# A change to a kernel

A Trainium2 kernel in raw Bass. Each change is traced through the code before it is run; then its result is given, and at the end why.

## The inputs

From the reference program:

~~~python
D_MODEL = 1024
BATCH = 1
SEQ = 512
DEPTH = 2
GRID_W = 64
CTX_LEN = 256
EPS = 1e-6
CONV_DIM = 512
CONV_WIDTH = 31
MLSTM_HEADS = 4
MLSTM_QK = 64
MLSTM_V = 128
MLSTM_CHUNK = 64
AB_SIZES = (CONV_DIM, CONV_DIM, MLSTM_HEADS * MLSTM_QK, MLSTM_HEADS * MLSTM_QK,
            MLSTM_HEADS * MLSTM_V, MLSTM_HEADS * MLSTM_V, 4 * MLSTM_HEADS)
AB_IN = sum(AB_SIZES)
AB_OUT = CONV_DIM + MLSTM_HEADS * MLSTM_V
MLA_HEADS = 16
MLA_Q_LORA = 512
MLA_KV_LORA = 256
MLA_NOPE = 64
MLA_ROPE = 32
MLA_V = 64
MLA_QK = MLA_NOPE + MLA_ROPE
MLA_IN = MLA_Q_LORA + MLA_KV_LORA + MLA_ROPE
ROPE_BASE = 10000.0
ATTN_BLOCK = 128
FFN_DIM = 2816
FFN_CONV_WIDTH = 3
DA_HEADS = 4
DA_HEAD_DIM = 64
DA_V_DIM = 2 * DA_HEAD_DIM
DA_QK = 2 * DA_HEADS * DA_HEAD_DIM
DA_WIDTH = DA_HEADS * DA_V_DIM
DIL_GROUPS = ((128, 1), (512, 4), (2048, 16))
DB_HEADS = 8
DB_HEAD_DIM = 64
DB_WIDTH = DB_HEADS * DB_HEAD_DIM
N_BRANCH = 2
FFN_HIDDEN = -(-8 * D_MODEL // (3 * 256)) * 256
Q_BLOCK = 128
def setup_inputs(seed=0):
    out = dict(first_inputs(seed))
    for name, value in second_inputs(seed + 1).items():
        if name != "x":
            out[name + "_2"] = value
    return out
def setup_inputs(seed=0):
    import zlib
    import numpy as np
    out = dict(_drawn_inputs(seed))
    spreads = {}
    factors = {'ab_ln_b': 4.162,
     'mla_q_norm': 8.0,
     'mla_q_gain': 8.0,
     'mla_k_gain': 8.0,
     'ffn_conv_b': 4.343}
    for name, (base, spread) in spreads.items():
        noise = np.random.default_rng([zlib.crc32(name.encode()), seed]).standard_normal(out[name].shape)
        drawn = base * np.exp(spread * noise) if base else spread * noise
        out[name] = jnp.asarray(drawn.astype(out[name].dtype))
    for name, factor in factors.items():
        out[name] = (out[name] * factor).astype(out[name].dtype)
    return out
~~~

## The kernel

This version passes the check below. Parts that the changes do not touch are left out, as marked.

~~~python
from contextlib import ExitStack
import concourse.bass as bass
import numpy as np
from concourse import mybir
F32 = mybir.dt.float32
F32R = mybir.dt.float32r
ACT = mybir.ActivationFunctionType
ALU = mybir.AluOpType
AX_X = mybir.AxisListType.X
P = 128
D = 1024
KD = D // P
T, C = 512, 256
# ... lines 14 to 22 left out
HEADS_A, NOPE, ROPE = 16, 64, 32
# ... lines 24 to 94 left out
def program(nc, stream, ada, xT, cT, cond, lam, pcol, cmat, trope, brope, bmask, out):
    with ExitStack() as ctx:
# ... lines 97 to 124 left out
        pB2 = ctx.enter_context(nc.psum_tensor("pB2", [P, 512], F32))
        bank = [pB[:, 0:512], pB[:, 512:1024], pB2[:, :]]
# ... lines 127 to 216 left out
        def pe_chunk(pe, g, src, width, n, kts=KD, between=None):
# ... lines 218 to 225 left out
        def pe_first_chunks(pe, g, count, ready, src, width, n, kts=KD):
# ... lines 227 to 249 left out
        def act_square(act, name, kt, src, n, ready=None):
# ... lines 251 to 283 left out
        def act_norm(act, name, src, n, width, src_ready=None, shift=None, dst=None, dst_free=None, eps=EPS, tile_ready=None, squares=True):
# ... lines 285 to 319 left out
        def dve_norm(dve, name, src, n, width, gain, shift=None, dst=None):
# ... lines 321 to 433 left out
        def pe_out(pe, g0, src, width, n, kts=KD, ready=None):
# ... lines 435 to 1154 left out
                last = dve.scalar_tensor_tensor(pk, half_of("S", m)[:, a * P:b * P], QK_M ** -0.5, pk, ALU.mult, ALU.mult)
# ... lines 1156 to 1241 left out
                    for t in range(NTOK[s] // P):
                        o = k % 2 * 512 + t * P
                        last = pe.transpose(pT[:, o:o + P], vfeat[k % 2][:, t * P:(t + 1) * P], ident)
                    last.then_inc(vm_turned, 1)
                if s == 1:
                    pe_gates(pe, i)
        def act_glu(act, s):
            n = NTOK[s]
            act.wait_ge(nlo_ready, norm_done("mix_ctx"))
            for j in range(CT):
                g = G_GLU[s] + 2 * j
                act_hi_part(act, g + 2)
                act.wait_ge(chunk_done, done(g))
                if s * CT + j >= 3:
                    gp = g - 6 if j >= 3 else G_GLU[0] + 2 * (CT + j - 3)
                    act.wait_ge(*ev(gp + 1))
                act.activation(sig_g[(s * CT + j) % 3][:, 0:n], bank[g % SLOTS][:, 0:n], ACT.Sigmoid).then_inc(evac[g % SLOTS], 1)
                act_hi_part(act, g + 3)
        def dve_glu(dve, s):
            n = NTOK[s]
            for j in range(CT):
                g = G_GLU[s] + 2 * j
                if s:
                    dve_taps(dve, 0, j, j + 1)
                dve.wait_ge(*ev(g))
                dve.wait_ge(chunk_done, done(g + 1))
                dve.tensor_tensor(up[s][:, j, PADW:PADW + n], bank[(g + 1) % SLOTS][:, 0:n], sig_g[(s * CT + j) % 3][:, 0:n], ALU.mult
                                  ).then_inc(evac[(g + 1) % SLOTS], 1)
        def act_qkvo(act, s):
            n, c0 = NTOK[s], SEQ0[s]
            for i in range(13):
                g = G_QKVO[s] + i
                act_hi_part(act, g + 2)
                act.wait_ge(chunk_done, done(g))
                b = bank[g % SLOTS][:, 0:n]
                if i == 0:
                    act.activation(grow[:, c0:c0 + n], b[0:40, :], ACT.Identity, bias=col("gate_row", 0, slice(0, 40))).then_inc(evac[g % SLOTS], 1)
                elif i < 5:
                    act.activation((qm if i < 3 else km)[:, (i - 1) % 2, c0:c0 + n], b, ACT.Copy).then_inc(evac[g % SLOTS], 1)
                elif i < 9:
                    if s * HEADS_M + i >= 7:
                        act.wait_ge(vm_turned, s * HEADS_M + i - 6)
                    act.activation(vfeat[(i - 5) % 2][:, 0:n], b, ACT.Copy).then_inc(evac[g % SLOTS], 1)
                else:
                    act.activation(sig_o[:, i - 9, c0:c0 + n], b, ACT.Sigmoid).then_inc(evac[g % SLOTS], 1)
                if 5 < i <= 9:
                    h, k = i - 6, s * HEADS_M + i - 6
                    act.wait_ge(vm_turned, k + 1)
                    act.activation(vm[:, c0 // P:(c0 + n) // P, h * (V_M + 1):h * (V_M + 1) + V_M],
                                   pT[:, k % 2 * 512:k % 2 * 512 + n].rearrange("p (a b) -> p a b", b=P), ACT.Copy).then_inc(vm_copied, 1)
                if s == 1 and i == 2:
                    act_gates(act)
        PAIRS_A, UNITS = HEADS_A // 2, HEADS_A * TB
        th = [view(0, 6, T), None]
        th_low = [th[0][:, 0:3, :], flat(attT)[:, 0:3 * T].rearrange("p (a b) -> p a b", b=T)]
        th_high = [th[0][:, 3:6, :], flat(xc)[:, 0:3 * T].rearrange("p (a b) -> p a b", b=T)]
        o_row = view(3584, T)
        qraw = [view(4096, T), under[:, 0, 7 * T:8 * T]]
        kraw = [view(4608, TC), hsum[:, :, :].rearrange("p a b -> p (a b)")]
        qf, kf = view(5376, 4, T), view(7424, 4, TC)
        va = view(10496, 6, 4 * 64)
        hsq_q = [under[:, 2 + b, 6 * T:7 * T] for b in range(2)]
        hsq_l = [under[:, 2 + b, 7 * T:8 * T] for b in range(2)]
        hsq_c = [view(3072 + b * C, C) for b in range(2)]
        hrt_ql, hrt_c = flat(attA)[:, 0:2 * T], flat(xc)[:, 3 * T:4 * T]
        amx, anm, asum, ars = small[:, 128:132], small[:, 132:136], small[:, 144:160], small[:, 160:176]
        q_src = (h_hi[:, 2 * TC:], h_lo[:, 2 * TC:])
        score = (pS, pB)
        turn_bank = (bank[2], pO[:, :])
        SCALE_A = QK_A ** -0.5
        a_s, a_m, a_e, a_t, a_ca, a_cd = sem("a_s"), sem("a_m"), sem("a_e"), sem("a_t"), sem("a_ca"), sem("a_cd")
        q_proj, q_sq, q_raw, q_step, q_sum, q_ln = (sem("q_proj"), sem("q_sq"), sem("q_raw"), sem("q_step"), sem("q_sum"), sem("q_ln"))
        k_proj, k_sq, k_raw, k_sum, k_ln = sem("k_proj"), sem("k_sq"), sem("k_raw"), sem("k_sum"), sem("k_ln")
        c_proj, c_sq, c_raw, c_sum, c_ln, c_rs = sem("c_proj"), sem("c_sq"), sem("c_raw"), sem("c_sum"), sem("c_ln"), sem("c_rs")
        qk_rs, head_ready, va_proj, va_copied = sem("qk_rs"), sem("head_ready"), sem("va_proj"), sem("va_copied")
        av_done, av_scaled, rows_ready, rows_done, rows_copied = (sem("av_done"), sem("av_scaled"), sem("rows_ready"), sem("rows_done"),
                                                                  sem("rows_copied"))
        kr_sq, kr_step, max_ready, scores_seen = sem("kr_sq"), sem("kr_step"), sem("max_ready"), sem("scores_seen")
        def turns_beside(p):
            a, b, g = 2 * p + 2, 2 * p + 3, p // 2
# ... lines 1322 to 1334 stand in the diff
                TURNS_A += _row
        TURNS_A += [("AV", PAIRS_A - 1), ("R", PAIRS_A - 1)]
        def g_query(n):
            return G_HEADS + 3 * (n // 4) + 2 * (n % 4 // 2)
        def g_keys(n):
            return G_HEADS + 3 * (n // 4) + 1
        def bank_of(turn):
            return turn_bank[TURNS_A.index(turn) % 2]
        def pe_bank_free(pe, turn):
            i = TURNS_A.index(turn) - 2
            if i < 0:
# ... lines 1346 to 1356 stand in the diff
                pe.wait_ge(k_ln, n + 1)
            elif what == "SC":
                pe.wait_ge(c_ln, n + 1)
            elif what == "V":
                pe.wait_ge(va_copied, n + 1)
            elif what == "AV":
                pe.wait_ge(av_scaled, n + 1)
            else:
                pe.wait_ge(rows_copied, n + 1)
        def pe_chunk_used(pe, g):
            pe.sem_inc(chunk_done, 1)
            if g < G_MLAOUT - SLOTS or g % SLOTS != 2:
                pe.sem_inc(evac[g % SLOTS], 1)
        def pe_turn(pe, turn):
            what, n = turn
            dst = bank_of(turn)
            pe_bank_free(pe, turn)
            o96 = ones[0:QK_A, 0:QK_A]
            if what == "Q":
                g = g_query(n)
                pe_wait_chunk(pe, g)
                last = pe_three(pe, dst, [(wt(g % SLOTS, n % 2 * 4 + kt), rows(*q_src, T, kt, 0, T)) for kt in range(4)])
                last.then_inc(q_proj, 1)
                if n % 2:
                    pe.wait_ge(q_proj, n + 1)
                    pe_chunk_used(pe, g)
            elif what == "K":
                g = g_keys(n)
                pe_wait_chunk(pe, g)
                pe_three(pe, dst, [(wt(g % SLOTS, n % 4 * 2 + kt), rows(h_hi, h_lo, TC, kt, C, TC)) for kt in range(2)]).then_inc(k_proj, 1)
            elif what == "C":
                g = g_keys(2 * n)
                for e in range(2):
                    last = pe_three(pe, dst[:, e * C:(e + 1) * C],
                                    [(wt(g % SLOTS, (2 * n + e) % 4 * 2 + kt), rows(h_hi, h_lo, TC, kt, 0, C)) for kt in range(2)])
                last.then_inc(c_proj, 1)
            elif what == "V":
                g = g_keys(4 * (n // 3))
                wv = [w_[:, g % SLOTS, :].rearrange("p (e k c) -> p k e c", e=4, k=2) for w_ in (w_hi, w_lo)]
                for t in (n % 3 * 2, n % 3 * 2 + 1):
                    last = pe_three(pe, dst[:, t % 2 * 256:t % 2 * 256 + 256].rearrange("p (e c) -> p e c", e=4),
                                    [(rows(h_hi, h_lo, TC, kt, t * P, (t + 1) * P), tuple(w_[:, kt, :, 64:128] for w_ in wv)) for kt in range(2)])
                last.then_inc(va_proj, 1)
                if n % 3 == 2:
                    pe.wait_ge(va_proj, n + 1)
                    pe_chunk_used(pe, g)
            elif what == "SQ":
                pe.wait_ge(q_sq, n + 1)
                pe.matmul(dst[0:QK_A, :], o96, hsq_q[n % 2][0:QK_A, :], start=True, stop=True).then_inc(q_sum, 1)
            elif what == "SK":
                pe.wait_ge(k_sq, n + 1)
                pe.matmul(dst[0:QK_A, :], o96, hsq_l[n % 2][0:QK_A, :], start=True, stop=True).then_inc(k_sum, 1)
            elif what == "SC":
                pe.wait_ge(c_sq, n + 1)
                for e in range(2):
                    last = pe.matmul(dst[0:QK_A, e * C:(e + 1) * C], o96, hsq_c[e][0:QK_A, :], start=True, stop=True)
                last.then_inc(c_sum, 1)
            elif what == "AV":
                pe.wait_ge(a_ca, 8 * n + 8)
                pe.wait_ge(a_cd, 8 * n + 8)
                pe.wait_ge(va_copied, 3 * (n // 2) + 3)
                for kt in range(6):
                    for e in range(2):
                        h = (2 * n + e) % 4
                        src = th_low[e][:, kt, :] if kt < 3 else th_high[e][:, kt - 3, :]
                        last = pe.matmul(dst[64 * e:64 * e + 64, :], va[:, kt, h * 64:h * 64 + 64], src, start=(kt == 0), stop=(kt == 5))
                last.then_inc(av_done, 1)
            else:
                pe.wait_ge(rows_ready, n + 1)
                for t in range(TB):
                    for e in range(2):
                        c = (8 * n + e * TB + t) % 16
                        last = pe.matmul(dst[64 * e:64 * e + 64, t * P:(t + 1) * P], ars[:, c:c + 1].to_broadcast([P, 64]), ident,
                                         start=True, stop=True)
                last.then_inc(rows_done, 1)
        def pe_unit_scores(pe, u):
            n, t = u // TB, u % TB
            if u >= 2:
                pe.wait_ge(a_e, u - 1)
            pe.wait_ge(head_ready, n + 1)
            lhs = qf[0:QK_A, n % 4, t * P:(t + 1) * P]
            pe.matmul(score[u % 2][:, 0:512], lhs, kf[0:QK_A, n % 4, 0:512], start=True, stop=True)
            pe.matmul(score[u % 2][:, 512:TC], lhs, kf[0:QK_A, n % 4, 512:TC], start=True, stop=True).then_inc(a_s, 1)
        def pe_unit_turn(pe, u):
            pe.wait_ge(a_e, u + 1)
            pe.wait_ge(a_ca, u)
            pe.wait_ge(a_cd, u)
            for k in range(6):
                o = k * P if k < 3 else 512 + (k - 3) * P
                last = pe.transpose(pT[:, o:o + P], attP[:, u % 2, k * P:(k + 1) * P], ident)
            last.then_inc(a_t, 1)
        def pe_mla_heads(pe):
            pe.wait_ge(nlo_ready, norm_done("ckv_lat"))
            for turn in FIRST_TURNS:
                if turn == ("SQ", 1):
                    pe_unit_scores(pe, 0)
# ... lines 1453 to 1458 stand in the diff
                for s, beside in enumerate(turns_beside(p)):
                    u = 8 * p + s
                    pe_unit_turn(pe, u)
                    for turn in beside[:-1]:
                        pe_turn(pe, turn)
                    if u + 2 < UNITS:
                        pe_unit_scores(pe, u + 2)
                    for turn in beside[-1:]:
                        pe_turn(pe, turn)
            pe_turn(pe, ("AV", PAIRS_A - 1))
            pe_turn(pe, ("R", PAIRS_A - 1))
            pe.wait_ge(a_e, UNITS)
            pe.wait_ge(rows_done, PAIRS_A)
            pe.sem_inc(o_turned, KD)
        def act_unit_exp(act, u):
            act.wait_ge(a_m, u + 1)
            if u >= 2:
                act.wait_ge(a_t, u - 1)
            if u >= 16:
                act.wait_ge(rows_ready, u // 8 - 1)
            act.activation(attP[:, u % 2, :], score[u % 2][:, 0:TC], ACT.Exp, bias=anm[:, u % 4:u % 4 + 1], scale=SCALE_A,
                           accum_out=asum[:, u % 16:u % 16 + 1]).then_inc(a_e, 1)
        def act_unit_copy(act, u):
            p, e, t = u // 8, u // TB % 2, u % TB
            act.wait_ge(a_t, u + 1)
            act.wait_ge(av_done, p)
            act.activation(th_low[e][:, :, t * P:(t + 1) * P], pT[:, 0:3 * P].rearrange("p (a b) -> p a b", b=P), ACT.Copy).then_inc(a_ca, 1)
        def act_turn(act, turn):
            what, n = turn
# ... lines 1488 to 1504 stand in the diff
                last.then_inc(c_sq, 1)
            elif what == "SQ":
                act.wait_ge(q_sum, n + 1)
                act.wait_ge(head_ready, n)
                act.activation(hrt_ql[0:QK_A, 0:T], src[0:QK_A, :], ACT.Ln, **w).then_inc(q_ln, 1)
            elif what == "SK":
                act.wait_ge(k_sum, n + 1)
                act.wait_ge(head_ready, n)
                act.activation(hrt_ql[0:QK_A, T:2 * T], src[0:QK_A, :], ACT.Ln, **w).then_inc(k_ln, 1)
                act.wait_ge(q_ln, n + 1)
                act.wait_ge(k_ln, n + 1)
                act.activation(hrt_ql[0:QK_A, :], hrt_ql[0:QK_A, :], ACT.Exp, scale=-0.5).then_inc(qk_rs, 1)
            elif what == "SC":
                act.wait_ge(c_sum, n + 1)
                act.wait_ge(head_ready, 2 * n)
                act.activation(hrt_c[0:QK_A, :], src[0:QK_A, :], ACT.Ln, **w).then_inc(c_ln, 1)
                act.wait_ge(c_ln, n + 1)
                act.activation(hrt_c[0:QK_A, :], hrt_c[0:QK_A, :], ACT.Exp, scale=-0.5).then_inc(c_rs, 1)
            elif what == "V":
                act.wait_ge(va_proj, n + 1)
                act.wait_ge(av_done, n // 3 * 2)
                t = n % 3 * 2
                act.activation(va[:, t:t + 2, :], src.rearrange("p (a b) -> p a b", a=2), ACT.Copy).then_inc(va_copied, 1)
            else:
                act.wait_ge(rows_done, n + 1)
                act.wait_ge(o_lo, n)
                act.activation(o_row, src, ACT.Copy).then_inc(rows_copied, 1)
        def act_pair_high(act, p):
            act.wait_ge(av_scaled, p + 1)
            act.activation(b_hi[:, p * T:(p + 1) * T], o_row, ACT.Copy).then_inc(o_hi, 1)
        def act_mla_heads(act):
            for b in range(2):
                act.activation(hsq_l[b][NOPE:QK_A, :], kraw[0][NOPE:QK_A, C:TC], ACT.Square)
                last = act.activation(hsq_c[b][NOPE:QK_A, :], kraw[0][NOPE:QK_A, 0:C], ACT.Square)
            last.then_inc(kr_sq, 1)
            act_hi_part(act, G_HEADS + 2)
            for turn in FIRST_TURNS:
                if turn == ("SQ", 1):
                    act_unit_exp(act, 0)
                    act_unit_exp(act, 1)
# ... lines 1545 to 1550 stand in the diff
                    u = 8 * p + s
                    act_unit_copy(act, u)
                    for turn in beside[:-1]:
                        act_turn(act, turn)
                    if u + 2 < UNITS:
                        act_unit_exp(act, u + 2)
                    for turn in beside[-1:]:
                        act_turn(act, turn)
                    if s == 1 and p:
                        act_pair_high(act, p - 1)
                    g = G_HEADS + 3 * (p // 2)
                    if p + 1 < PAIRS_A and p % 2 and s == 4:
                        act_hi_part(act, g + 6)
                    if p % 2 == 0 and s in (4, 6):
                        act_hi_part(act, g + (4 if s == 4 else 5))
            act_turn(act, ("R", PAIRS_A - 1))
            act_pair_high(act, PAIRS_A - 1)
        def dve_unit_max(dve, u):
            p = u % 4
            dve.wait_ge(a_s, u + 1)
            dve.tensor_reduce(amx[:, p:p + 1], score[u % 2][:, 0:TC], AX_X, ALU.max).then_inc(max_ready, 1)
            dve.wait_ge(max_ready, u + 1)
            dve.tensor_scalar(anm[:, p:p + 1], amx[:, p:p + 1], -SCALE_A, None, ALU.mult).then_inc(a_m, 1)
        def dve_unit_copy(dve, u):
            p, e, t = u // 8, u // TB % 2, u % TB
            dve.wait_ge(a_t, u + 1)
            dve.wait_ge(av_done, p)
            dve.tensor_copy(th_high[e][:, :, t * P:(t + 1) * P], pT[:, 512:512 + 3 * P].rearrange("p (a b) -> p a b", b=P)).then_inc(a_cd, 1)
# ... lines 1579 to 1592 stand in the diff
                dve.tensor_tensor(qraw[b][r, :], qraw[b][r, :], cosm[r, :], ALU.mult).then_inc(q_step, 1)
# ... lines 1594 to 1605 stand in the diff
                last.then_inc(c_raw, 1)
        def dve_head(dve, n):
            b = n % 2
            dve.wait_ge(q_step, 2 * n + 2)
            dve.wait_ge(k_raw, n + 1)
            dve.wait_ge(c_raw, n // 2 + 1)
            dve.wait_ge(qk_rs, n + 1)
            dve.wait_ge(c_rs, n // 2 + 1)
            if n >= 4:
                dve.wait_ge(a_s, TB * (n - 3))
            dve.tensor_tensor(qf[0:QK_A, n % 4, :], qraw[b][0:QK_A, :], hrt_ql[0:QK_A, 0:T], ALU.mult)
            dve.tensor_tensor(kf[0:QK_A, n % 4, C:TC], kraw[b][0:QK_A, C:TC], hrt_ql[0:QK_A, T:2 * T], ALU.mult)
            dve.tensor_tensor(kf[0:QK_A, n % 4, 0:C], kraw[b][0:QK_A, 0:C], hrt_c[0:QK_A, b * C:(b + 1) * C], ALU.mult).then_inc(head_ready, 1)
        def dve_pair_rows(dve, p):
            dve.wait_ge(a_e, 8 * p + 8)
            dve.wait_ge(rows_done, max(p - 1, 0))
            o = p % 2 * 8
            dve.reciprocal(ars[:, o:o + 8], asum[:, o:o + 8]).then_inc(rows_ready, 1)
        def dve_pair_scale(dve, p):
            dve.wait_ge(av_done, p + 1)
            dve.wait_ge(rows_copied, p + 1)
            dve.tensor_tensor(o_row, bank_of(("AV", p)), o_row, ALU.mult).then_inc(av_scaled, 1)
        def dve_pair_low(dve, p):
            dve.wait_ge(o_hi, p + 1)
            o = slice(p * T, (p + 1) * T)
            dve.tensor_tensor(b_lo[:, o], o_row, b_hi[:, o].bitcast(F32), ALU.subtract).then_inc(o_lo, 1)
        def dve_mla_heads(dve):
            r, r2 = slice(NOPE, QK_A), slice(QK_A, P)
            dve.wait_ge(kr_sq, 1)
            kr = kraw[0]
            dve.tensor_scalar(kr[NOPE:P, :], kr[NOPE:P, :], col("k_gain", 0, slice(NOPE, P)), None, ALU.mult).then_inc(kr_step, 1)
            dve.wait_ge(kr_step, 1)
            dve.tensor_tensor(mt1[r, :], kr[r2, C:TC], sinm[r2, :], ALU.mult)
            dve.tensor_tensor(kr[r, C:TC], kr[r, C:TC], cosm[r, :], ALU.mult).then_inc(kr_step, 1)
            dve.wait_ge(kr_step, 2)
            dve.tensor_tensor(kr[r, C:TC], kr[r, C:TC], mt1[r, :], ALU.add).then_inc(kr_step, 1)
            dve.wait_ge(kr_step, 3)
            dve.tensor_copy(kraw[1][r, :], kr[r, :]).then_inc(kr_step, 1)
            dve.wait_ge(kr_step, 4)
            for turn in FIRST_TURNS:
                if turn == ("SQ", 1):
# ... lines 1647 to 1671 stand in the diff
                        dve_head(dve, 2 * p + 3)
            dve_pair_scale(dve, PAIRS_A - 1)
            dve.wait_ge(av_scaled, PAIRS_A)
            dve.sem_inc(evac[2], 1)
            dve_pair_low(dve, PAIRS_A - 1)
        def pe_mla_in(pe):
            pe_first_chunks(pe, G_MLA[0], 2, normed("mla_lat"), H, T, T)
            pe_norm(pe, "mla_ctx", C)
            items(pe, 5, SLOTS, lambda m: pe_chunk(pe, m + G_MLA[0], H, T, T), 2)
            pe.wait_ge(nlo_ready, norm_done("mla_ctx"))
            items(pe, 3, SLOTS, lambda m: pe_chunk(pe, m + G_MLA[1], B, C, C))
        def act_mla_in(act):
            r = slice(NOPE, P)
            dsts = [cq[:, j, :] for j in range(4)] + [ckv[:, j, C:TC] for j in range(2)] + [kraw[0][r, C:TC]]
            for g0, n, ds_ in ((G_MLA[0], T, dsts), (G_MLA[1], C, [ckv[:, j, 0:C] for j in range(2)] + [kraw[0][r, 0:C]])):
                for j, dst in enumerate(ds_):
                    if j or g0 != G_MLA[0]:
                        act_hi_part(act, g0 + j + 2)
                    act.wait_ge(chunk_done, done(g0 + j))
                    rows_ = r if j == len(ds_) - 1 else slice(0, P)
                    act.activation(dst, bank[(g0 + j) % SLOTS][rows_, 0:n], ACT.Copy).then_inc(evac[(g0 + j) % SLOTS], 1)
        def dve_permute(dve):
            for kt in range(KD):
                dve.wait_ge(perm_a, kt + 1)
                dve.tensor_copy(x[:, kt, :], nt[:, kt % 3, :]).then_inc(perm_b, 1)
        def act_permute(act):
            act.wait_ge(*ev(g_ffn_end(1)))
            for kt in range(KD):
                if kt >= 3:
                    act.wait_ge(perm_b, kt - 2)
                act.activation(nt[:, kt % 3, :].rearrange("p (q j t) -> p q j t", q=TB, j=4),
                               x[:, kt, :].rearrange("p (q t j) -> p q j t", q=TB, j=4), ACT.Copy).then_inc(perm_a, 1)
        TURNS = 8
        PAIRS = TURNS * TB
        CHUNK = 3 * KD
        EARLY = 4
        def diff(u):
            return u % 2 == 0
        def slot(u):
            return u // 2 + (0 if diff(u) else HEADS_D)
        def diff_no(l, u):
            return l * HEADS_D + u // 2
        def finish_at(u):
            return 2 if diff(u) else 1
        def late(u):
            return diff(u) and u > 0
        def turn_chunks(u):
            return 12 * (u // 2) + (0 if diff(u) else 3), 3 if diff(u) else 9
        PAIR_CHUNKS = 3 * HEADS_D + 9 * 4
        TURN_OF = [u for u in range(TURNS) for _ in range(turn_chunks(u)[1])]
        def kind(k):
            u = TURN_OF[k]
            first, n = turn_chunks(u)
            j = k - first
            return ("v", j - 2 * n // 3) if j >= 2 * n // 3 else ("qk"[j % 2], j // 2)
        ROPE_NO = [sum(kind(c)[0] != "v" for c in range(k)) for k in range(PAIR_CHUNKS)]
        V_NO = [sum(kind(c)[0] == "v" for c in range(k)) for k in range(PAIR_CHUNKS)]
        N_ROPES, N_VS = 32, 16
        def turn_start(u):
            at = turn_chunks(u)[0] + turn_chunks(u)[1] if u < TURNS else PAIR_CHUNKS + EARLY - 1
            return at * CHUNK
        def parts(u, t):
            a, n = turn_start(u), turn_start(u + 1) - turn_start(u)
            a, n = a + n * t // TB, n * (t + 1) // TB - n * t // TB
            return a, a + n // 3, a + 2 * n // 3, a + n
        def ends(a, b):
            return range(a // CHUNK, b // CHUNK)
        def in_part(u, t, part):
            if t < 0:
                u, t = u - 1, TB - 1
            if u < 0:
                return ends(2 * CHUNK, turn_start(0)) if part == 2 else range(0)
            p = parts(u, t)
            return ends(p[part], p[part + 1])
        def values_in(chunks):
            return [k for k in chunks if k < PAIR_CHUNKS and kind(k)[0] == "v"]
        def ropes_in(chunks):
            return [k for k in chunks if k < PAIR_CHUNKS and kind(k)[0] != "v"]
        def halves(c):
            return slice(c * 64, c * 64 + 64)
# ... lines 1752 to 2591 left out
~~~

## The check

Each version is built for the chip and then run in the instruction-level simulator with its race detector on. The run must end, and the outputs must be finite and agree with the reference within bounds. A version can fail by a data race, a semaphore race, a deadlock, NaN or inf, wrong values, a read of memory that it has not written, or a refusal by the build. The simulator fills memory that was never written with NaN and refuses most reads of bytes that still belong to an earlier tile.

## Change 1, to the kernel above

~~~diff
--- before.py
+++ after.py
@@ -1322,13 +1322,16 @@
             if p + 1 == PAIRS_A:
                 return [[] for _ in range(8)]
             if p % 2:
-                return [[("Q", a)], [("K", a), ("C", p + 1)], [("SQ", a), ("SK", a)], [("SC", p + 1), ("Q", b)], [("K", b)], [("SQ", b)],
+                return [[("K", a)], [("C", p + 1)], [("SQ", a), ("SK", a)], [("SC", p + 1), ("Q", b)], [("K", b)], [("SQ", b)],
                         [("SK", b)], []]
-            return [[("Q", a)], [("K", a), ("C", p + 1)], [("K", b), ("V", 3 * g)], [("V", 3 * g + 1), ("V", 3 * g + 2)],
-                    [("SQ", a), ("SK", a), ("SC", p + 1)], [("Q", b)], [("SQ", b), ("SK", b)], []]
+            return [[("K", a)], [("C", p + 1), ("K", b)], [("V", 3 * g), ("V", 3 * g + 1)], [("SQ", a), ("SK", a)],
+                    [("V", 3 * g + 2), ("SC", p + 1)], [("Q", b)], [("SQ", b), ("SK", b)], []]
+        def turn_ahead(p):
+            return [("Q", 2 * p + 2)] if p + 1 < PAIRS_A else []
         FIRST_TURNS = [("Q", 0), ("K", 0), ("C", 0), ("SQ", 0), ("SK", 0), ("SC", 0), ("Q", 1), ("K", 1), ("SQ", 1), ("SK", 1)]
         TURNS_A = list(FIRST_TURNS)
         for _p in range(PAIRS_A):
+            TURNS_A += turn_ahead(_p)
             if _p:
                 TURNS_A += [("AV", _p - 1), ("R", _p - 1)]
             for _row in turns_beside(_p):
@@ -1346,11 +1349,11 @@
                 return
             what, n = TURNS_A[i]
             if what == "Q":
-                pe.wait_ge(q_raw, n + 1)
+                pe.wait_ge(q_sq, n + 1)
             elif what == "K":
-                pe.wait_ge(k_raw, n + 1)
+                pe.wait_ge(k_sq, n + 1)
             elif what == "C":
-                pe.wait_ge(c_raw, n + 1)
+                pe.wait_ge(c_sq, n + 1)
             elif what == "SQ":
                 pe.wait_ge(q_ln, n + 1)
             elif what == "SK":
@@ -1453,6 +1456,8 @@
                     pe_unit_scores(pe, 1)
                 pe_turn(pe, turn)
             for p in range(PAIRS_A):
+                for turn in turn_ahead(p):
+                    pe_turn(pe, turn)
                 if p:
                     pe_turn(pe, ("AV", p - 1))
                     pe_turn(pe, ("R", p - 1))
@@ -1488,17 +1493,17 @@
             src = bank_of(turn)
             w = dict(bias=EPS, scale=1.0 / QK_A)
             if what == "Q":
-                act.wait_ge(q_proj, n + 1)
+                act.wait_ge(q_raw, n + 1)
                 if n >= 2:
                     act.wait_ge(q_sum, n - 1)
                 act.activation(hsq_q[n % 2][0:QK_A, :], src[0:QK_A, :], ACT.Square).then_inc(q_sq, 1)
             elif what == "K":
-                act.wait_ge(k_proj, n + 1)
+                act.wait_ge(k_raw, n + 1)
                 if n >= 2:
                     act.wait_ge(k_sum, n - 1)
                 act.activation(hsq_l[n % 2][0:NOPE, :], src[0:NOPE, :], ACT.Square).then_inc(k_sq, 1)
             elif what == "C":
-                act.wait_ge(c_proj, n + 1)
+                act.wait_ge(c_raw, n + 1)
                 act.wait_ge(c_sum, n)
                 for e in range(2):
                     last = act.activation(hsq_c[e][0:NOPE, :], src[0:NOPE, e * C:(e + 1) * C], ACT.Square)
@@ -1545,6 +1550,8 @@
                 act_turn(act, turn)
             act_hi_part(act, G_HEADS + 3)
             for p in range(PAIRS_A):
+                for turn in turn_ahead(p):
+                    act_turn(act, turn)
                 if p:
                     act_turn(act, ("R", p - 1))
                 for s, beside in enumerate(turns_beside(p)):
@@ -1579,14 +1586,15 @@
         def dve_turn(dve, turn):
             what, n = turn
             b = n % 2
-            src = bank_of(turn)
             r, r2 = slice(NOPE, QK_A), slice(QK_A, P)
             kg = col("k_gain", 0, slice(0, NOPE))
+            src = None if what == "rotary" else bank_of(turn)
             if what == "Q":
-                dve.wait_ge(q_sq, n + 1)
+                dve.wait_ge(q_proj, n + 1)
                 if n >= 2:
                     dve.wait_ge(head_ready, n - 1)
                 dve.tensor_scalar(qraw[b], src, col("q_gain"), None, ALU.mult).then_inc(q_raw, 1)
+            elif what == "rotary":
                 dve.wait_ge(q_raw, n + 1)
                 dve.wait_ge(q_step, 2 * n)
                 dve.tensor_tensor(mt1[r, :], qraw[b][r2, :], sinm[r2, :], ALU.mult)
@@ -1594,12 +1602,12 @@
                 dve.wait_ge(q_step, 2 * n + 1)
                 dve.tensor_tensor(qraw[b][r, :], qraw[b][r, :], mt1[r, :], ALU.add).then_inc(q_step, 1)
             elif what == "K":
-                dve.wait_ge(k_sq, n + 1)
+                dve.wait_ge(k_proj, n + 1)
                 if n >= 2:
                     dve.wait_ge(head_ready, n - 1)
                 dve.tensor_scalar(kraw[b][0:NOPE, C:TC], src[0:NOPE, :], kg, None, ALU.mult).then_inc(k_raw, 1)
             elif what == "C":
-                dve.wait_ge(c_sq, n + 1)
+                dve.wait_ge(c_proj, n + 1)
                 dve.wait_ge(head_ready, 2 * n)
                 for e in range(2):
                     last = dve.tensor_scalar(kraw[e][0:NOPE, 0:C], src[0:NOPE, e * C:(e + 1) * C], kg, None, ALU.mult)
@@ -1647,25 +1655,34 @@
                     dve_unit_max(dve, 0)
                     dve_unit_max(dve, 1)
                 dve_turn(dve, turn)
+                if turn[0] == "Q":
+                    dve_turn(dve, ("rotary", turn[1]))
                 if turn == ("SC", 0):
                     dve_head(dve, 0)
             dve_head(dve, 1)
             for p in range(PAIRS_A):
+                for turn in turn_ahead(p):
+                    dve_turn(dve, turn)
                 if p:
                     dve_pair_scale(dve, p - 1)
                 for s, beside in enumerate(turns_beside(p)):
                     u = 8 * p + s
                     dve_unit_copy(dve, u)
-                    if s == (4 if p % 2 else 5) and p + 1 < PAIRS_A:
-                        dve_head(dve, 2 * p + 2)
                     for turn in beside[:-1]:
                         dve_turn(dve, turn)
                     if u + 2 < UNITS:
                         dve_unit_max(dve, u + 2)
                     for turn in beside[-1:]:
                         dve_turn(dve, turn)
+                    if s == 0 and p + 1 < PAIRS_A:
+                        dve_turn(dve, ("rotary", 2 * p + 2))
                     if s == 1 and p:
                         dve_pair_low(dve, p - 1)
+                    if p + 1 < PAIRS_A:
+                        if s == (4 if p % 2 else 5):
+                            dve_head(dve, 2 * p + 2)
+                        if s == (4 if p % 2 else 6):
+                            dve_turn(dve, ("rotary", 2 * p + 3))
                     if s == 6:
                         dve_pair_rows(dve, p)
                     if s == 7 and p + 1 < PAIRS_A:
~~~

### Trace

1. Hunks in order.
- `turns_beside` drops `("Q", a)` and reshuffles rows. `turn_ahead(p)` puts Q(2p+2) before AV/R in `TURNS_A`, which shifts bank parity (`turn_bank` = bank[2], pO).
- `pe_bank_free` waits q_sq/k_sq/c_sq in place of q_raw/k_raw/c_raw.
- PE, ACT and DVE pair loops run `turn_ahead(p)` first.
- `act_turn` Q/K/C wait q_raw/k_raw/c_raw in place of the proj semaphores.
- `dve_turn` Q/K/C wait the proj semaphores. The rotary arithmetic becomes a separate turn "rotary" with `src = None`.
- `dve_mla_heads` places the rotary turns, and moves `dve_head(2p+2)` after the row's turns.

2. Bank handover. For Q, PE does `then_inc(q_proj)`, DVE waits q_proj n+1, reads the bank and increments q_raw. ACT waits q_raw n+1, reads and increments q_sq, and PE's reuse waits q_sq n+1. This is a chain PE, DVE, ACT, PE, so ACT and DVE never read one bank together, and the last reader frees it. K and C have the same form. For C, DVE's two reads carry one increment on the second. VectorE is strict FIFO and the next op starts only after the drain, so the first read is over too. ACT's C squares likewise increment on the last in a FIFO.

3. Did ACT's dropped q_proj wait, or DVE's dropped q_sq wait, order something else? ACT inherits q_proj through q_raw. DVE's first Q0 writes qraw[0] (view 4096..4607), and before that `dve.wait_ge(kr_sq, 1)` puts DVE behind all ACT work up to the kr squares. ACT reads no qraw rows, and its later reads of kraw do not exist. Nothing is exposed.

4. Turn list by hand. FIRST_TURNS are 0..9. For p=0: Q2 10, K2 11, C1 12, K3 13, V0 14, V1 15, SQ2 16, SK2 17, V2 18, SC1 19, Q3 20, SQ3 21, SK3 22. For p=1: Q4 23, AV0 24, R0 25, K4 26, C2 27, SQ4 28, SK4 29, SC2 30, Q5 31, K5 32, SQ5 33, SK5 34. For p=2: Q6 35, AV1 36. PE's program order matches: ahead, AV, R, then `beside[:-1]`, scores, `beside[-1:]`. All engines use `bank_of`, so parity stays consistent.

5. First trips, looking for a cycle. C0 (2) needs q_sq 1: DVE Q0 then ACT Q0. SQ0 needs k_sq 1, SK0 needs c_sq 1, SC0 needs q_ln 1. DVE runs Q0, rotary 0 (q_step 0 to 2), K0, C0, then `dve_head(0)` after SC0, needing q_step 2, k_raw 1, c_raw 1, qk_rs 1 and c_rs 1. Each comes from earlier turns. Q1 needs k_ln 1, K1 needs c_ln 1. PE scores 0 and 1 need head_ready 1, given by head 0. SQ1 needs q_sq 2, which ACT issues before its exp(0). Head 1 needs q_step 4 and qk_rs 2. No cycle.

6. p=0 loop. Q2 needs q_ln 2; DVE Q2 needs head_ready 1. K2 needs k_ln 2. C1 needs q_sq 3, K3 needs k_sq 3, V0 needs c_sq 2, V1 needs k_sq 4. SQ2 needs va_copied 1, SK2 va_copied 2, V2 q_ln 3, SC1 k_ln 3, Q3 va_copied 3, SQ3 c_ln 2, SK3 q_sq 4. All are produced in earlier rows or earlier on their queues. DVE row 5: Q3 waits q_proj 4 and head_ready 2, then head 2 waits q_step 6, which rotary 2 at s=0 gave. Could PE's Q3 need head 2? Before Q3, PE has scores(7), n=1, which needs head_ready 2 only. ACT's SQ3 at row 6 waits head_ready 3, given at s=5. Scores(8) in row 6 waits the same.

7. Rotary 3 runs at s=6 after q_raw 4, waits q_step 6 and reaches 8. Head 3 at s=7 waits q_step 8. mt1 is rewritten only after `wait_ge(q_step, 2 * n)`, which covers the previous add; the key phase's mt1 use ended under kr_step 4.

8. Odd trip p=1. Q4 needs q_ln 4, and DVE Q4 needs head_ready 3, long met. AV0 needs k_ln 4. R0 needs q_sq 5: DVE issues Q4 before `dve_pair_scale(0)`, and ACT issues Q4 before R0. If DVE's scale came first it would block; it does not. R0 needs rows_ready 1, from s=6 of p=0. K4 needs av_scaled 1, and scale needs rows_copied 1. C2 needs rows_copied 1. SQ4 needs k_sq 5, SK4 c_sq 3, SC2 q_ln 5, Q5 k_ln 5, K5 c_ln 3, SQ5 q_sq 6, SK5 k_sq 6. DVE s=4: K5 (head_ready 4), head 4 (q_step 10 from rotary 4, a_s 4), rotary 5. SQ5 on ACT in row 5 waits head_ready 5. Closed.

9. Do the raw buffers survive until their head reads them? Q(n) and K(n) wait head_ready n-1, so head n-2, the last reader of that parity, is done. C waits head_ready 2n for both kraw halves. K3 now lands in row 1 before head 2, but writes kraw[1], whose reader head 1 is done. hsq_l[1] is guarded by k_sum 2, hsq_c by c_sum n. hrt_c is rewritten by SC1 after head_ready 2 and hrt_ql by SQ n after head_ready n.

10. Weight chunks. Completion order must stay G, G+1, G+2: Q1, then V2 in row 4, then Q3 in row 5. The early Q2 uses G+2, split before the loop; Q4 uses G+3, split after FIRST_TURNS; Q6 uses G+5, split at p=0 s=6; Q8 uses G+6, split at p=1 s=4. ACT's `act_hi_part(g+4)` at s=4 may need G+1 released. V2 is in `beside[:-1]` of that row, ahead of it on both PE and ACT. G+5 at s=6 follows Q3. The body of `act_hi_part` and the weight stream are left out, but these positions give no cycle.

11. Values for pair 2: V3 on ACT waits av_done 2, and AV1 is issued at the start of p=2, before V3. AV0 in p=1 reads heads 0..3 written in p=0. Good.

12. Last trip p=7: `turn_ahead` is empty and the rows are empty. AV6, R6, AV7 and R7 run as before. The total number of turns is unchanged (13 and 10 per pair type), so AV7 keeps its bank, and `evac[2]` is incremented after av_scaled 8. Rotary guards `p + 1 < PAIRS_A` match the Q turns, so rotary 15 is last.

13. Legality: the rotary operands and partition slices are the old ones. `("rotary", n)` never reaches `TURNS_A.index`, because `src` is None there. No memory is added.

14. Weighing. No race, cycle or stale value was found. The riskiest access is ACT's square of the Q bank beside DVE's scaling read, together with PE's reuse of it; `act.wait_ge(q_raw, n + 1)` and `pe.wait_ge(q_sq, n + 1)` close it. What remains is the unseen weight stream. The forecast is a pass.

Verdict before the run: it passes the check (chance of passing: 88 in 100).

### Result

The version passed the check. It also gave the right result on a Trainium2 chip.

## Why change 1 passed

A near version failed with a data race:

~~~text
PsumBankConflict: PSUM bank conflict (core 0): Activation READ(pB2) and the earlier DVE READ(pB2) both use PSUM bank 2, partitions 0-31, and nothing orders them: the earlier instruction is DVE instruction #709 and engine Activation is only synchronized with DVE instructions through #703.
[cut]
~~~

From that version to this one:

~~~diff
--- before.py
+++ after.py
@@ -1351,11 +1351,8 @@
             if what == "Q":
                 pe.wait_ge(q_sq, n + 1)
-                pe.wait_ge(q_raw, n + 1)
             elif what == "K":
                 pe.wait_ge(k_sq, n + 1)
-                pe.wait_ge(k_raw, n + 1)
             elif what == "C":
                 pe.wait_ge(c_sq, n + 1)
-                pe.wait_ge(c_raw, n + 1)
             elif what == "SQ":
                 pe.wait_ge(q_ln, n + 1)
@@ -1497,15 +1494,15 @@
             w = dict(bias=EPS, scale=1.0 / QK_A)
             if what == "Q":
-                act.wait_ge(q_proj, n + 1)
+                act.wait_ge(q_raw, n + 1)
                 if n >= 2:
                     act.wait_ge(q_sum, n - 1)
                 act.activation(hsq_q[n % 2][0:QK_A, :], src[0:QK_A, :], ACT.Square).then_inc(q_sq, 1)
             elif what == "K":
-                act.wait_ge(k_proj, n + 1)
+                act.wait_ge(k_raw, n + 1)
                 if n >= 2:
                     act.wait_ge(k_sum, n - 1)
                 act.activation(hsq_l[n % 2][0:NOPE, :], src[0:NOPE, :], ACT.Square).then_inc(k_sq, 1)
             elif what == "C":
-                act.wait_ge(c_proj, n + 1)
+                act.wait_ge(c_raw, n + 1)
                 act.wait_ge(c_sum, n)
                 for e in range(2):
~~~

Most at risk was the double read of each projection bank: DVE scales it into `qraw`/`kraw` and ACT squares it. In `dve_turn`, Q, K and C now wait `q_proj`, `k_proj` and `c_proj`. The near version's ACT waited on those same semaphores, so both engines could read at once. Its message names an ACT read and an earlier DVE read of pB2, bank 2, partitions 0-31, with ACT synchronized with DVE only through #703 while the read is #709. The repair adds no ordering but the three ACT waits in the Q, K and C turns, and it passed, so the pair belongs to one of those turns; the message does not say which.

`act.wait_ge(q_raw, n + 1)`, with its `k_raw` and `c_raw` twins, now puts ACT's square after DVE's read. The kernel before the change had the mirror order: ACT on `q_proj`, DVE on `q_sq`.

The near version's extra `pe.wait_ge(q_raw, n + 1)` guarded only PE's reuse, not the two readers. It can go, because `q_sq` n+1 now implies `q_raw` n+1.

The deciding rule stands in the message and in the Trainium skill's PSUM page: two engines in one bank and quadrant collide, two reads included. The page gives error 1004 and wrong read data on trn2. The near version on a chip: not run.

The trace in hindsight. Step 2 decided it, with the chain PE, DVE, ACT, PE. It contains one false step: "the next op starts only after the drain". The Trainium skill's VectorE page says that an op that is not held starts earlier; C's two DVE reads rest on in-order issue and the increment on the last.

Step 11 is false in "AV0 in p=1 reads heads 0..3": `h = (2 * n + e) % 4` gives heads 0 and 1; V0 to V2 write all four.

The recounted turn numbers 0 to 36, semaphore values, chunk indices and the 13 and 10 turns hold. Step 10 rested partly on left-out lines (`act_hi_part`, the weight stream); the passing run settles that doubt for this build.

To carry over. When a change reverses which of ScalarE and VectorE reads a PSUM bank first, check that what the second reader waits on implies that the first reader's read is over, as the first reader's own increment does and the increment of the matmul they both read does not, and that what PE's reuse waits on implies the same of the last reader.
